# A change to a kernel

A Trainium2 kernel in raw Bass. Each change is traced through the code before it is run; then its result is given, and at the end why.

## The inputs

From the reference program:

~~~python
D_MODEL = 1024
BATCH = 1
SEQ = 512
DEPTH = 2
DEC_BATCH = 8
DEC_SEQ = 1
PAST_LEN = 1024
PAGE_SIZE = 128
ROPE_THETA = 10000.0
LN_EPS = 1e-5
NEG_INF = -1e30
ALPHA = (2 * DEPTH) ** 0.25
BETA = (8 * DEPTH) ** -0.25
N_EVEN = (DEPTH + 1) // 2
N_ODD = DEPTH // 2
WINDOW = 128
SWA_HEADS = 8
SWA_KV_HEADS = 2
SWA_HEAD_DIM = 64
SWA_GROUP = SWA_HEADS // SWA_KV_HEADS
RET_HEADS = 8
RET_DK = 64
RET_DV = 64
RET_CHUNK = 128
SWA_Q_W = SWA_HEADS * SWA_HEAD_DIM
SWA_KV_W = SWA_KV_HEADS * SWA_HEAD_DIM
RET_QK_W = RET_HEADS * RET_DK
RET_V_W = RET_HEADS * RET_DV
EVEN_SPLITS = (SWA_Q_W, SWA_KV_W, SWA_KV_W, RET_QK_W, RET_QK_W, RET_V_W, RET_V_W)
EVEN_IN_W = SWA_Q_W + 2 * SWA_KV_W + 2 * RET_QK_W + 2 * RET_V_W
EVEN_OUT_W = SWA_Q_W + RET_V_W
MLA_HEADS = 8
MLA_Q_RANK = 256
MLA_KV_RANK = 128
MLA_NOPE = 64
MLA_ROPE = 32
MLA_V = 64
MLA_IN_W = MLA_Q_RANK + MLA_KV_RANK + MLA_ROPE
MLA_ROW_W = MLA_KV_RANK + MLA_ROPE
Q_BLOCK = 128
N_MEM = 256
MEM_HEADS = 4
MOE_TOP_K = 2
~~~

The reference program's inputs, by name, type and shape:

~~~text
x_prompt: float32 [1, 512, 1024]
x_sample: float32 [8, 1, 1024]
mem_prompt: float32 [1, 256, 1024]
cache_swa_k: float32 [1, 8, 128, 2, 64]
cache_swa_v: float32 [1, 8, 128, 2, 64]
state_ret: float32 [1, 8, 8, 64, 64]
cache_mla: float32 [1, 80, 128, 160]
page_table: int32 [8, 8]
cache_mem_k: float32 [2, 8, 256, 4, 64]
cache_mem_v: float32 [2, 8, 256, 4, 64]
w_in_even: float32 [1, 1024, 2816]
swa_sink: float32 [1, 8]
ret_gn_g: float32 [1, 512]
ret_gn_b: float32 [1, 512]
w_out_even: float32 [1, 1024, 1024]
w_in_odd: float32 [1, 1024, 416]
mla_q_norm: float32 [1, 256]
mla_kv_norm: float32 [1, 128]
w_uq: float32 [1, 256, 768]
w_uk: float32 [1, 128, 8, 64]
w_uv: float32 [1, 128, 8, 64]
w_out_odd: float32 [1, 512, 1024]
w_mem_q: float32 [2, 1024, 256]
w_mem_k: float32 [2, 1024, 256]
w_mem_v: float32 [2, 1024, 256]
w_mem_o: float32 [2, 256, 1024]
moe_w_group: float32 [2, 1024, 4]
moe_b_group: float32 [2, 4]
moe_w_router: float32 [2, 1024, 16]
moe_b_router: float32 [2, 16]
moe_w_in: float32 [2, 16, 1024, 512]
moe_w_out: float32 [2, 16, 256, 1024]
ln_g: float32 [2, 3, 1024]
ln_b: float32 [2, 3, 1024]
~~~

## The kernel

This version passes the check below. Parts that the changes do not touch are left out, as marked.

~~~python
from contextlib import ExitStack
import numpy as np
import concourse.bass as bass
from concourse import mybir
F32 = mybir.dt.float32
I32 = mybir.dt.int32
U32 = mybir.dt.uint32
ALU = mybir.AluOpType
ACT = mybir.ActivationFunctionType
AX = mybir.AxisListType
P = 128
D = 1024
KD = D // P
SEQ = 512
DB = 8
T = SEQ + DB
HALF = T // 2
NT = 5
ROWS = [128, 128, 128, 128, 8]
# ... lines 20 to 24 left out
NE = 16
NPAGE = 8
ROW_W = 160
SLOTS = 5
ARENA = 20928
PIECE = 2048
EXTRA_SLOTS = 4
CLEAR_SLOTS = 2
LATE_SLOTS = 2
ALL_SLOTS = SLOTS + EXTRA_SLOTS + LATE_SLOTS
# ... lines 35 to 37 left out
BLOCKS_M = NE * CAP // P
NB = BLOCKS_M + SPILL
SCATTERED = (BLOCKS_M, BLOCKS_M - 2)
# ... lines 41 to 44 left out
LIMITS, TOKENS, UNFILLED, EPSILON, IOTA, OWN, SELECT, HEAD_CHUNK, SAMPLE_OF = 44, 52, 57, 58, 60, 192, 208, 16, 232
# ... lines 46 to 108 left out
    before = np.arange(NE)[None, :] < np.arange(NE)[:, None]
# ... lines 110 to 121 left out
def sliding_steps(n):
    out = [("S", 0), ("S", 1), ("W", 0)]
    for i in range(n):
        out += [("T", i)] + ([("S", i + 2)] if i + 2 < n else []) + [("W", i + 1), ("O", i)]
# ... lines 126 to 138 left out
def shared_before(i, t):
    return sum(not alone(n, t) for n in range(i))
# ... lines 141 to 158 left out
def memory_job(l, name, *rest):
    norm_of = {"y": ("y", 3 * l), "x": ("xT", 3 * l), "mo": ("y", 3 * l + 1), "xm": ("xT", 3 * l + 1), "kc": ("kcT", l), "ms": ("msS", l),
# ... lines 161 to 166 left out
PAGE_PE = keys("""pcT.0 pcT.1 pcT.2 pcT.3 pcT.4 pS.0 pcT.5 row.0 pcT.6 pcT.7 pS.1 row.1 pT.0 pTn.0 pT.1 pTn.1 pO.0 pO.1 pOt""")
PAGE_ACT = keys("""pcT.1 pcT.3 pcT.5 pcT.6 exp.0 exp.1 pT.0 pTn.0 pT.1 pTn.1 pO.0 pO.1""")
PAGE_DVE = keys("""pcT.0 pcT.2 pcT.4 max.0 pcT.7 scale.0 max.1 scale.1""")
GAIN_BLOCKS = 6
SP_REQUESTS = 5
def block_experts(b):
    return [(4 * b + q) // 3 for q in range(4)]
def first_block(e):
    return CAP * e // P
def last_block(e):
    return (CAP * e + CAP - 1) // P
def block_order():
    out = [("X", 0), ("H", 0), ("X", 1)]
    for b in range(BLOCKS_M):
        out += [("H", b + 1)] if b + 1 < BLOCKS_M else []
        out += [("T", b)]
        out += [("X", b + 2)] if b + 2 < BLOCKS_M else []
        out += [("Y", b)]
    return out
LATENT_ACT = keys("""xT.0 sq.1 sq.2 mkV xT.1 sq.3 oin.0 xT.2 oin.1 xT.3 sq.4 oinT.0 oin.2 xT.4 oinT.1 oin.3 oinT.2 oin.4 ukT oinT.3 oinT.4""")
LATENT_PE = [("xT", 2, 0), ("oin", 0), ("xT", 2, 1), ("oi2", 0), ("xT", 2, 2), ("oin", 1), ("xT", 2, 3), ("oinT", 0), ("oin", 2), ("xT", 2, 4), ("oinT", 1),
             ("oin", 3), ("oinT", 2), ("oin", 4), ("ukT",), ("qn", 0), ("oinT", 3), ("qn", 1), ("oinT", 4)]
# ... lines 189 to 195 stand in the diff
def psum_jobs():
    jobs = []
    jobs += [("xT", -1, t) for t in range(NT)]
    jobs += [("qa", j) for j in range(4)] + [("ka",), ("va",)]
    jobs += [("kaTok",), ("qr", 0)]
    for step, i in sliding_steps(len(SWA_BLOCKS)):
        jobs += SWA_WEAVE[i] if step == "W" else [("swa" + step, i)]
    jobs += SWA_SAMPLE
    for n in range(4):
        jobs += [("retS", n), ("retK", n)] + RET_WEAVE.get(("K", n), [])
        jobs += [("retO", n), ("retU", n)] + RET_WEAVE.get(("U", n), [])
        if n:
            jobs += [("retG", n - 1)]
    for l in range(DEPTH):
        if l == 1:
            jobs += [("mkv", 1, 0), ("mkv", 1, 1)] + [key for key in LATENT_PE if key[0] != "oi2"]
            jobs += [("qn", j) for j in (2, 3)]
            jobs += [("qrope", 0)]
            jobs += [("ql", h) for h in range(8)]
            for t in range(NT):
                jobs += ([("qrope", t)] if t else []) + ([("qrT", t - 1)] if t else [])
            jobs += [("qrT", 4)]
# ... lines 218 to 229 left out
def decoder_step(nc, io, outs):
# ... lines 231 to 235 left out
    W = []
    def last_of(key):
        return max(((*key, t) for t in range(NT)), key=lambda k: J[k])
    def piece(name, src, shape, last):
        W.append((name, src, shape, last))
# ... lines 241 to 248 left out
    for l in range(DEPTH):
# ... lines 250 to 266 left out
        for e in range(NE):
            first, last = first_block(e), last_block(e)
            for i in range(2):
                pieces.append((J[("moeH", l, first)], ("wi", l, e, i),
                               io["moe_w_in"][l, e].rearrange("(p k) n -> p k n", k=KD)[:, 4 * i:4 * i + 4, :],
                               (4, 512), ("moeH", l, last) if i else ("moeH half", l, last)))
            pieces.append((J[("moeY", l, first)], ("wo", l, e), io["moe_w_out"][l, e].rearrange("(k p) n -> p k n", p=P),
                           (2, 1024), ("moeY", l, last)))
        for first_use, *rest in sorted(pieces, key=lambda p: (p[0], p[1][-1] if p[1][0] == "wi" else 0)):
            piece(*rest)
        if l == 0:
            memory_pieces(1)
    WI = {w[0]: n for n, w in enumerate(W)}
    def order_of(last):
        return J[("moeH", *last[1:])] - 0.5 if last[0] == "moeH half" else J[last]
    PLACE, held = [], {}
    for n, (name, src, shape, last) in enumerate(W):
        slots = range(ALL_SLOTS if name[0] in ("wi", "wo") else SLOTS)
        if name in (("mk", 1), ("mv", 1)):
            slots = range(SLOTS, SLOTS + EXTRA_SLOTS)
        def free_from(q):
            released = order_of(W[held[q][-1]][3]) if q in held else -1
            if q >= SLOTS + EXTRA_SLOTS:
                return max(released, J[("rt", name[1])])
            return max(released, J[("lg", 0, NT - 2)]) if q >= SLOTS + CLEAR_SLOTS and name[1] == 0 else released
        slot = min(slots, key=free_from)
# ... lines 293 to 298 stand in the diff
        def sb(name, shape, dt=F32):
            return ctx.enter_context(nc.sbuf_tensor(name, shape, dt))
        def sem(name):
            return ctx.enter_context(nc.semaphore(name))
        PS = ctx.enter_context(nc.psum_tensor("PS", [P, 4, 1024], F32))
        ring = sb("ring", [P, SLOTS, PIECE])
        x = sb("x", [P, NT, D])
        xT = sb("xT", [P, KD, T])
        oT = xT
        ident = sb("ident", [P, P])
        cosf = sb("cosf", [P, T])
        sinf = sb("sinf", [P, T])
        rope_t = sb("rope_t", [P, NT, 64])
        band = sb("band", [P, 256])
        decay = sb("decay", [P, 8, P])
        qdec = sb("qdec", [P, 4, P])
        small = sb("small", [P, SMALL])
        lnc = sb("lnc", [P, 3 * DEPTH, 2, KD])
        route = qdec
        block_tokens = sb("block_tokens", [P, NB], U32)
        slot_dest = sb("slot_dest", [P, NB], U32)
        spill = sb("spill", [1, 1 + SPILL], I32)
        lnb = sb("lnb", [P, 2, D])
# ... lines 322 to 327 left out
        pT = sb("pT", [P, 2, 1024])
# ... lines 329 to 340 left out
        arena = sb("arena", [P, ARENA])
        at = [0]
        def part(*dims, at0=None):
            n = int(np.prod(dims))
            o = at[0] if at0 is None else at0
            if at0 is None:
                at[0] += n
                assert at[0] <= ARENA, at[0]
            v = arena[:, o:o + n]
# ... lines 350 to 386 left out
        Ss = pT[:, :, :].rearrange("p a (b c) -> p (a b c)", b=2).rearrange("p (b j e) -> p b j e", b=8, j=4)
        mem_tok = pbuf
        memF = (part(KD, 256, at0=0), pT[:, :, :].rearrange("p a (k q) -> p (a k) q", q=256))
# ... lines 390 to 396 left out
        assert at[0] <= ARENA - EXTRA_SLOTS * PIECE
# ... lines 398 to 436 left out
        slot_token = part(NB - SCATTERED[1])
        assert at[0] <= ARENA - EXTRA_SLOTS * PIECE
        y_front = part(3, 2, D, at0=4160)
        y_of = [y_front[:, t] for t in range(3)] + [pbuf, pT]
        centred_rows = [xT[:, :, :].rearrange("p k n -> p (k n)")[:, D * i:D * i + D] for i in range(4)] + [pT[:, 0, :]]
# ... lines 442 to 465 left out
        x_flat = xT[:, :, :].rearrange("p k n -> p (k n)")
        natr = x_flat[:, 0:2 * D]
        turned_pages = [pbuf[:, 0, :], pbuf[:, 1, :], x_flat[:, 2 * D:3 * D], pT[:, 0, :],
                        x_flat[:, 3 * D:4 * D], pT[:, 1, :], pbuf[:, 0, :], pbuf[:, 1, :]]
# ... lines 470 to 474 left out
        pTp = pT[:, :, :].rearrange("p a (g r) -> p a g r", g=NPAGE)
        names = ["mem_loaded", "const_in", "ident_in", "router_in", "sink_in", "gn_in", "cache_in",
                 "state_in", "newk_in", "kc_in", "vc_in", "odd_in", "ptab_in", "pages_in", "late_pages_in", "ln_in", "stored",
                 "var_ready", "rstd_ready", "x_ready", "last_ready", "swapped", "rope_done", "keys_copied", "negmax_ready", "probs_ready",
# ... lines 479 to 486 left out
        slot_landed = [sem(f"slot_landed{i}") for i in range(ALL_SLOTS)]
        x_in = [sem(f"x_in{t}") for t in range(NT)]
        xs_in = [sem(f"xs_in{i}") for i in range(3)]
        y_out = [sem(f"y_out{i}") for i in range(2)]
        y_in = [[sem(f"y_in{t}_{c}") for c in range(2)] for t in range(NT)]
        added = [sem(f"added{t}") for t in range(NT)]
        normed = [sem(f"normed{t}") for t in range(NT)]
        shared = [sem(f"shared{t}") for t in range(NT)]
        spill_s = [{n: sem(f"spill{l}_{n}") for n in ("weights_in", "xs_in", "pe", "act", "dve", "y_out", "steps", "table_in", "table", "tokens")} for l in range(DEPTH)]
        n_stored = [0]
        def pair(key):
            return PS[:, J[key] % 4, :]
        def full(eng, key):
            n = J[key]
            eng.wait_ge(pair_full[n % 4], n // 4 + 1)
        def free(ins, key):
            ins.then_inc(pair_free[J[key] % 4], 1)
        def taken(eng, key):
            n = J[key]
            eng.wait_ge(pair_free[n % 4], n // 4 + 1)
        def wait_normed(eng, i, t):
            eng.wait_ge(normed[t], i + 1)
# ... lines 509 to 532 stand in the diff
            return l * len(range(i % bufs, n, bufs)) + i // bufs + 1
        def filled_over(eng, l):
            taken(eng, ("table", l))
            return eng.value_load(spill[0:1, 0:1], min_val=0, max_val=SPILL)
        def spilled(eng, l):
            return eng.If(filled_over(eng, l) > 0)
        def request_pages(eng, b, signal):
            for i in range(b * NPAGE, b * NPAGE + NPAGE):
                r = eng.value_load(ptab[0:1, i:i + 1], min_val=0, max_val=79)
                page = io["cache_mla"][0, bass.ds(r, 1)].rearrange("o p r -> p (o r)")
                eng.dma_start(nat[:, i, :], page[:, 0:P]).then_inc(s[signal], 16)
                eng.dma_start(natr[:, 32 * i:32 * i + 32], page[:, P:ROW_W]).then_inc(s[signal], 16)
        def bank_pos(h):
            return 2 * (h % 2) + h // 2
        ATT = [("swa", i, b) for i, b in enumerate(SWA_BLOCKS)]
        ATT += [("mem0", i, b) for i, b in enumerate(MEM_BLOCKS)]
        ATT += [("mla", i, b) for i, b in enumerate(MLA_BLOCKS)]
        ATT += [("mem1", i, b) for i, b in enumerate(MEM_BLOCKS)]
        A0 = {}
        for n, (k, i, b) in enumerate(ATT):
            A0.setdefault(k, n)
        BLOCKS = {"swa": SWA_BLOCKS, "mem0": MEM_BLOCKS, "mem1": MEM_BLOCKS, "mla": MLA_BLOCKS}
        def att_key(kind, step, i):
# ... lines 556 to 559 left out
        def _(sp):
            def load(dst, src, signal):
                sp.dma_start(dst, src).then_inc(s[signal], 16)
            load(ident[:, :], io["c_ident"], "ident_in")
            for t in range(NT):
                src = io["x_prompt"][0, t * P:t * P + P] if t < 4 else io["x_sample"].rearrange("b s d -> (b s) d")
                sp.dma_start(x[0:ROWS[t], t, :], src).then_inc(x_in[t], 16)
            def released(n):
                last = W[n][3]
                if last[0] == "moeH half":
                    sp.wait_ge(s["half_hidden"], BLOCKS_M * last[1] + last[2] + 1)
                else:
                    full(sp, last)
            def load_piece(n):
                name, src, shape, last = W[n]
                slot, use, before = PLACE[n]
                if before is not None:
                    released(before)
                if name[0] in ("mk", "mv"):
                    pass
                elif slot >= SLOTS + EXTRA_SLOTS:
                    full(sp, ("rt", name[1]))
                elif slot >= SLOTS:
                    for t in (3, 4):
                        full(sp, ("y", 3 * name[1], t))
                    if name[1] == 0 and slot >= under_early_ln:
                        for t in range(NT):
                            wait_normed(sp, 1, t)
                        sp.wait_ge(xs_in[0], 16)
                    sp.wait_ge(s["states_out"], 16 * 2 * (DB + 1))
                    sp.wait_ge(s["stores_out"], 1)
                sp.dma_start(wview(name), src).then_inc(slot_landed[slot], 16)
            def spilled_weights(l, n):
                sem_ = spill_s[l]
                with spilled(sp, l):
                    for slot in range(3):
                        released(max(m for m in range(n) if PLACE[m][0] == slot))
                    for j in range(SPILL):
                        if j:
                            sp.wait_ge(sem_["pe"], PER_SPILL[l][0] * j)
                        e = sp.value_load(spill[0:1, 1 + j:2 + j], min_val=0, max_val=NE - 1)
                        sp.dma_start(ring[:, 0:2, :].rearrange("p a (k n) -> p (a k) n", n=512),
                                     io["moe_w_in"][l, bass.ds(e, 1)].rearrange("o (p k) n -> p (o k) n", k=KD)
                                     ).then_inc(sem_["weights_in"], 16)
                        sp.dma_start(ring[:, 2, :].rearrange("p (k n) -> p k n", k=2),
                                     io["moe_w_out"][l, bass.ds(e, 1)].rearrange("o (k p) n -> p (o k) n", p=P)
                                     ).then_inc(sem_["weights_in"], 16)
                    sp.wait_ge(sem_["pe"], PER_SPILL[l][0] * SPILL)
                    if l == 0:
                        sp.wait_ge(sem_["y_out"], 16 * SPILL)
            def expert_rows(l):
                for i in range(2):
                    sp.wait_ge(y_out[i], 16 * BLOCKS_M // 2 * (l + 1))
                for t in range(NT):
                    if t >= NT - 2:
                        full(sp, (("memF", 1, 1), ("mkv", 1, 1))[t - NT + 2])
                    for c in range(2):
                        first = c * T + t * P
                        sp.dma_start(y_of[t][0:ROWS[t], c, :], y_tok[l][first:first + ROWS[t], :]).then_inc(y_in[t][c], 16)
            def memory_cache(l):
                if l:
                    full(sp, ("uv", 3))
                    sp.wait_ge(s["rows_out"], 16 * NT)
                else:
                    full(sp, ("sO",))
                    sp.wait_ge(s["stores_out"], 1)
                    for par in range(2):
                        for b in range(DB):
                            sp.dma_start(ret_s[0, b].rearrange("(j t) k e -> t k j e", t=2)[par],
                                         Ss[par * 64:par * 64 + 64, b, :, :]).then_inc(s["states_out"], 16)
                        sp.dma_start(ret_p[0, 0].rearrange("(j t) k e -> t k j e", t=2)[par], S[par * 64:par * 64 + 64, :, :]
                                     ).then_inc(s["states_out"], 16)
                for b in range(DB):
                    load(Kc[:, b, :, :], io["cache_mem_k"][l, b].rearrange("(c p) h d -> p c (h d)", p=P), "kc_in")
                if l == 0:
                    sp.wait_ge(s["gated_ready"], 5)
                for b in range(DB):
                    load(Vc[:, b, :, :], io["cache_mem_v"][l, b].rearrange("(c p) h d -> p c (h d)", p=P), "vc_in")
            pages_before = WI[("out", 1, 0)]
            for n in range(len(W)):
                if W[n][0][0] == "mk":
                    full(sp, ("memT", 0, 3) if W[n][0][1] else ("swS",))
                    load(mem_tok[:, :, :], io["mem_prompt"][0].rearrange("(m p) d -> p m d", p=P), "mem_loaded")
                if W[n][0] == ("uk",):
                    spilled_weights(0, n)
                if n == pages_before:
                    sp.wait_ge(s["ptab_in"], 16)
                    sp.wait_ge(s["moe_done"], 1)
                    full(sp, ("oin", 4))
                    for b in range(SP_REQUESTS):
                        request_pages(sp, b, "pages_in")
                if W[n][0][0] == "mo":
                    memory_cache(W[n][0][1])
# ... lines 653 to 658 stand in the diff
                if n < NT - 1:
                    sp.wait_ge(s["last_ready"], n + 1)
                    sp.dma_start(dst, x[0:ROWS[t], t, :]).then_inc(s["x_stored"], 16)
                else:
                    for h in range(2):
                        sp.wait_ge(s["last_ready"], n + 1 + h)
                        sp.dma_start(dst[:, 512 * h:512 * h + 512], x[0:ROWS[t], t, 512 * h:512 * h + 512]).then_inc(s["x_stored"], 16)
            sp.wait_ge(s["x_stored"], 16 * (NT + 1))
        @block.gpsimd
        def _(pool):
            step = [0]
            def load(dst, src, signal):
                pool.dma_start(dst, src).then_inc(s[signal], 16)
            def store(dst, src):
                pool.dma_start(dst, src).then_inc(s["stored"], 16)
                n_stored[0] += 1
            def load_ln(i, into=lnb):
                load(into[:, 0, :], io["ln_g"][i // 3, i % 3].partition_broadcast(P), "ln_in")
                load(into[:, 1, :], io["ln_b"][i // 3, i % 3].partition_broadcast(P), "ln_in")
            n_rstd = [0]
            def power(v):
                n_rstd[0] += 1
                pool.wait_ge(s["var_ready"], n_rstd[0])
                pool.tensor_tensor(v, v, small[0:v.shape[0], 36:36 + v.shape[1]], ALU.pow).then_inc(s["rstd_ready"], 1)
            def gains(i, t):
# ... lines 684 to 690 left out
                full(pool, ("xT", i, t))
# ... lines 692 to 695 left out
                pool.tensor_tensor(x[0:r, t, :], x[0:r, t, :], lnb[0:r, 1, :], ALU.add).then_inc(s["x_ready"], 1)
# ... lines 697 to 701 left out
            def dispatch(l):
# ... lines 703 to 709 left out
                    pool.indirect_dma_start(xs[:, buf, :], None, x_rows[:, :],
                                            bass.IndirectOffsetOnAxis(ap=block_tokens[:, b:b + 1], axis=0)).then_inc(signal, 16)
                def rows_out(buf, b, signal):
                    pool.indirect_dma_start(y_tok[l][:, :], bass.IndirectOffsetOnAxis(ap=slot_dest[:, b:b + 1], axis=0), ybuf[:, buf, :], None,
                                            bounds_check=2 * T - 1, oob_is_err=False).then_inc(signal, 16)
                for b in range(3):
                    rows_in(b, b, xs_in[b])
                if l:
                    pool.wait_ge(s["cleared"], 16 * 9)
                for b in range(BLOCKS_M):
                    if b + 3 < BLOCKS_M:
                        full(pool, ("moeX", l, b))
                        rows_in(b % 3, b + 3, xs_in[b % 3])
                    if b < NT:
                        gains(3 * l + 1, b)
                    if b == NT:
                        pool.wait_ge(s["x_ready"], NT * (2 * l + 1))
                        load_ln(3 * l + 2)
                        if l == 0:
                            load(kvg[:, :], io["mla_kv_norm"][0].partition_broadcast(P), "odd_in")
                            pool.dma_start(qg[:, :], io["mla_q_norm"][0].rearrange("(k p) -> p k", p=P),
                                           allow_slow_non_contiguous=True).then_inc(s["odd_in"], 16)
# ... lines 732 to 747 stand in the diff
                    pool.wait_ge(sem_["tokens"], 1)
                    for j in range(SPILL):
                        if j:
                            pool.wait_ge(sem_["pe"], PER_SPILL[l][0] * j)
                        rows_in(0, BLOCKS_M + j, sem_["xs_in"])
                        if l == 0:
                            pool.wait_ge(sem_["act"], 3 * j + 3)
                            rows_out(0, BLOCKS_M + j, sem_["y_out"])
            load(cosf[:, :], io["c_cos"], "rope_in")
            load(sinf[:, :], io["c_sin"], "rope_in")
            landed(pool, ("ein", 0))
            load(band[:, :], io["c_band"], "const_in")
            load(sinkb[:, :], io["sink_by_bank"].partition_broadcast(P), "sink_in")
            for r0 in (0, 64):
                load(sinkr[r0:r0 + 64, :], io["sink_rows"].rearrange("(r o) -> r o", o=1), "sink_in")
            load(ptab[:, :], io["page_table"].rearrange("(o b) g -> o (b g)", o=1), "ptab_in")
            full(pool, ("qa", 0))
            load(small[:, :], io["c_small"], "const_in")
            load(decay[:, :, :], io["c_decay"], "const_in")
            load(qdec[:, :, :], io["c_qdec"], "const_in")
            load(rope_t[:, :, :], io["c_rope"], "const_in")
            for dst, name in ((Kw, "cache_swa_k"), (Vw, "cache_swa_v")):
# ... lines 770 to 792 left out
            for first in range(0, 2 * T, P):
                n = min(P, 2 * T - first)
                load(y_tok[1][first:first + n, :], io["c_zeros"][0:n, :], "cleared")
# ... lines 796 to 830 left out
            for l in range(DEPTH):
                if l == 1:
# ... lines 833 to 839 left out
                    pool.wait_ge(s["x_ready"], NT * 2)
# ... lines 841 to 854 left out
        def _(pe):
# ... lines 856 to 862 left out
            def unread_products(o, n, right=ident):
                for _ in range(n):
                    pe.matmul(o, ident[:, :], right[:, 0:o.shape[1]], start=True, stop=True)
            def transpose_x(i, t):
                key = ("xT", i, t)
# ... lines 868 to 887 left out
            def attention_steps(kind, score, apply):
# ... lines 889 to 905 left out
                def step_o(i):
# ... lines 907 to 910 left out
                    v = pT[:, (base + i) % 2, :].rearrange("p (c g q) -> p c g q", g=g, q=P)
                    close(apply(i, o, blocks[i], v), key)
                return {"S": step_s, "T": step_t, "O": step_o}
            def attention(kind, score, apply, order, between=None):
                steps = {**attention_steps(kind, score, apply), "W": between}
# ... lines 916 to 953 left out
            taken(pe, ("xT", -1, 4))
            xk = lambda k: xT[:, k, :]
# ... lines 956 to 962 left out
            def tokens(key, name, tiles, cols):
# ... lines 964 to 967 left out
                for n, t in enumerate(tiles):
                    for k in range(KD):
                        mm = pe.matmul(o[0:ROWS[t], n * width:n * width + width], xT[:, k, tile_cols(t)], w[:, k, cols],
# ... lines 971 to 979 left out
            def project(key):
                if key[0] in ("qr", "kr"):
                    chunks(key[0], 3 if key[0] == "qr" else 5, key[1])
                elif key[0] == "vgs":
                    o = open_(key)
                    for k in range(KD):
                        for q in range(4):
                            mm = pe.matmul(o[32 * q:32 * q + 8, 0:256], xT[:, k, tile_cols(4)], wview(("ein", 7 + q))[:, k, :],
# ... lines 988 to 1153 left out
            def state_output_back():
# ... lines 1155 to 1157 left out
                for par in range(2):
                    for i in range(2):
                        at_ = SAMPLE_OF + 8 * (2 * i + par)
                        mm = pe.matmul(o[0:8, 256 * par:256 * par + 256], small[:, at_:at_ + 8], o_state[:, i, :, :], start=(i == 0), stop=(i == 1))
# ... lines 1162 to 1192 left out
            def memory_stage(l):
# ... lines 1194 to 1196 left out
                def queries(t):
                    key = ("mq", l, t)
                    o = open_(key)
                    taken(pe, ("xT", 3 * l, t))
# ... lines 1201 to 1210 left out
                    for j in range(2):
                        for k in range(KD):
                            mm = pe.matmul(o[:, j * r:j * r + r], w[:, k, j * P:j * P + P], xT[:, k, tile_cols(t)], start=(k == 0), stop=(k == KD - 1))
# ... lines 1214 to 1295 left out
                def logits(t):
# ... lines 1297 to 1300 left out
                    taken(pe, ("xT", 3 * l + 1, t))
                    for k in range(KD):
                        q = k % 4
                        mm = pe.matmul(o[32 * q:32 * q + 32, 0:ROWS[t]], wr[:, l, k, :], xT[:, k, tile_cols(t)],
                                       start=(k < 4), stop=(k >= 4), **quarter(q))
                    close(mm, key)
                def logits_back(t):
                    key = ("rt", l)
                    o = open_(key) if t == 0 else pair(key)
                    if t == NT - 1:
                        taken(pe, ("xT", 3 * l + 1, t))
                        for k in range(KD):
                            pe.matmul(o[0:DB, t * 32:t * 32 + 20], xT[:, k, tile_cols(t)], wr[:, l, k, 0:20], start=(k == 0), stop=(k == KD - 1))
# ... lines 1314 to 1324 left out
            def experts(l):
# ... lines 1326 to 1396 left out
                def step_h(b):
# ... lines 1398 to 1404 left out
                    for c in range(2):
                        for e in sorted(set(of)):
# ... lines 1407 to 1414 left out
                def step_y(b):
# ... lines 1416 to 1418 left out
                    for e in sorted(set(of)):
# ... lines 1420 to 1434 left out
                with pe.If(spill_count > 0):
# ... lines 1436 to 1446 left out
                    win = ring[:, 0:2, :].rearrange("p a (k n) -> p (a k) n", n=512)
                    wout = ring[:, 2, :].rearrange("p (k n) -> p k n", k=2)
# ... lines 1449 to 1481 left out
            def held_blocks():
                pe.wait_ge(s["held_ready"], 2)
                for t in LAST_TILES:
# ... lines 1485 to 1487 left out
                    for i in range(2):
                        b = SCATTERED[1] + i
# ... lines 1490 to 1499 left out
            def latent_attention():
# ... lines 1501 to 1508 left out
                def oin(t, halves_of_it=range(2)):
                    key = ("oin", t)
                    if halves_of_it[0] == 0:
# ... lines 1512 to 1514 left out
                        taken(pe, ("xT", 2, t))
                    else:
                        o = pair(key)
                    for c in halves_of_it:
                        landed(pe, ("oin", c))
                        for k in range(4):
                            for q, cols in enumerate(LATENT_GROUPS if t == NT - 1 else [slice(0, 416)]):
                                mm = pe.matmul(o[32 * q:32 * q + ROWS[t], 0:cols.stop - cols.start], xT[:, 4 * c + k, tile_cols(t)],
# ... lines 1523 to 1546 left out
                steps = {"xT": transpose_x, "oin": lambda t: oin(t) if t else oin(t, [0]), "oi2": lambda t: oin(t, [1]), "oinT": oin_back, "ukT": latent_keys, "qn": lambda j: query_half(j, 0)}
# ... lines 1548 to 1646 left out
                def page_probs(i):
                    key = ("pT", i)
# ... lines 1649 to 1678 left out
                steps = {"pcT": page_latents, "pS": lambda i: open_(("pS", i)), "row": page_scores, "pT": page_probs,
# ... lines 1680 to 1699 left out
        def halves(ap):
            if ap.shape[1] == 1024:
# ... lines 1702 to 1710 left out
        def raw_gate(what, i):
            flat = xT[:, :, :].rearrange("p k n -> p (k n)")
# ... lines 1713 to 1720 left out
        def _(act):
# ... lines 1722 to 1730 left out
            def take_xT(i, tiles=range(NT)):
                for t in tiles:
                    r = ROWS[t]
                    if i >= 0:
                        key = ("xT", i, t)
                        full(act, key)
                        dst, src = lambda k: xT[:, k, tile_cols(t)], lambda k: pair(key)[:, chunk_cols(k, r)]
# ... lines 1738 to 1744 left out
                    take(("xT", i, t), xT[:, :, tile_cols(t)].rearrange("p (a k) q -> p a k q", a=2),
# ... lines 1746 to 1758 left out
            def take_memory(key):
# ... lines 1760 to 1762 left out
                elif key[0] == "mkv":
# ... lines 1764 to 1788 left out
            def take_projected(key):
                if key[0] == "qr":
                    swap(5 + key[1])
                elif key[0] == "kr":
                    swap(9 + key[1])
                elif key[0] == "vr":
                    i = key[1]
                    take(key, v_tok[:, 0:4, P + 256 * i:P + 256 * i + 256], lambda o: o.rearrange("p (t n) -> p t n", t=4))
                elif key[0] == "g":
# ... lines 1798 to 1815 left out
            def attention_steps(kind):
# ... lines 1817 to 1829 left out
                def probs_turned(i):
                    cols = blocks[i][2] * blocks[i][3]
                    take(att_key(kind, "T", i), pT[:, (base + i) % 2, 0:cols], lambda o: o[:, 0:cols])
                def outputs(i):
# ... lines 1834 to 1837 left out
                    elif kind == "swa":
# ... lines 1839 to 1883 left out
            for key in SWA_SAMPLE_ACT:
                if key[0] in ("vr", "g", "vgs"):
                    take_projected(key)
                elif key == ("raw",):
# ... lines 1888 to 1891 left out
                elif key == ("kwT",):
                    take(key, pbuf[:, 0, :], lambda o: o)
                elif key == ("swS",):
                    window_exps()
                elif key == ("swT",):
                    take(key, pTw, lambda o: o[:, 0:256].rearrange("p (i r) -> p i r", i=2))
                elif key == ("swO",):
# ... lines 1899 to 1902 left out
            for n in range(4):
                for at_ in ("K", "U"):
                    for key in RET_WEAVE.get((at_, n), []):
# ... lines 1906 to 1919 left out
            def memory_stage(l):
# ... lines 1921 to 1925 left out
                def queries(t):
                    r = ROWS[t]
                    at_ = 512 if t == NT - 1 else 0
                    take(("mq", l, t), qmT[:, :, tile_cols(t)], lambda o: o[:, at_:at_ + 2 * r].rearrange("p (c q) -> p c q", c=2))
# ... lines 1930 to 1965 left out
            def experts(l):
# ... lines 1967 to 1992 left out
                def step_y(b):
                    key = ("moeY", l, b)
                    if b >= 2:
                        act.wait_ge(y_out[b % 2], 16 * uses(BLOCKS_M, 2, l, b - 2))
# ... lines 1997 to 2013 left out
                with spilled(act, l):
                    per = PER_SPILL[l][0]
                    rows_at = spill_rows if l else ybuf[:, 0, :]
                    if l == 0:
                        act.wait_ge(y_out[0], 16 * uses(BLOCKS_M, 2, l, BLOCKS_M - 2))
                    act.wait_ge(sem_["tokens"], 1)
                    for j in range(SPILL):
# ... lines 2021 to 2025 left out
                        if j and l == 0:
                            act.wait_ge(sem_["y_out"], 16 * j)
                        act.activation(rows_at, PS[:, 2, :], ACT.Copy, scale=slot_gate[:, BLOCKS_M + j:BLOCKS_M + j + 1]).then_inc(sem_["act"], 1)
            def latent_attention():
# ... lines 2030 to 2061 left out
                steps = {"mkV": lambda: take_memory(("mkv", 1, 1)), "xT": lambda t: take_xT(2, range(t, t + 1)), "sq": spread, "oin": latent_squares, "oinT": back,
# ... lines 2063 to 2099 left out
                steps = {"pcT": page_latents, "exp": page_exps,
                         "pT": lambda i: take(("pT", i), pTp[:, i, :, :], lambda o: o.rearrange("p (g r) -> p g r", g=NPAGE)),
# ... lines 2102 to 2123 left out
        def _(dve):
# ... lines 2125 to 2369 left out
            def residual(i, t):
                r = ROWS[t]
                xt = x[0:r, t, :]
                if i == 3:
                    dve.wait_ge(s["x_ready"], NT + t + 1)
                elif i == 0:
# ... lines 2376 to 2378 left out
                if t == NT - 1:
                    for q in range(4):
                        xq = xt[:, 256 * q:256 * q + 256]
                        ins = dve.scalar_tensor_tensor(xq, xq, ALPHA, pair(key)[32 * q:32 * q + 8, 0:256], ALU.mult, ALU.add)
                    free(ins, key)
                else:
                    free(dve.scalar_tensor_tensor(xt, xt, ALPHA, pair(key)[0:r, :], ALU.mult, ALU.add), key)
# ... lines 2386 to 2397 left out
            def to_xT(i, t):
                key = ("xT", i, t)
                r = ROWS[t]
                full(dve, key)
                for k in range(SHARE, KD):
                    ins = dve.tensor_scalar(xT[:, k, tile_cols(t)], pair(key)[:, chunk_cols(k, r)], lnc[:, i, 0, k:k + 1],
                                            lnc[:, i, 1, k:k + 1], ALU.mult, ALU.add)
                ins.then_inc(shared[t], 1)
            def memory_stage(l):
# ... lines 2407 to 2414 left out
                def gains(t):
                    xt = x[0:ROWS[t], t, :]
                    full(dve, ("xT", 3 * l, t))
# ... lines 2418 to 2420 left out
                    link(dve.tensor_tensor(xt, xt, rows_of[0:ROWS[t], 0, :], ALU.mult))
                    link(dve.tensor_tensor(xt, xt, rows_of[0:ROWS[t], 1, :], ALU.add))
# ... lines 2423 to 2429 left out
            def first_add(i, t):
                r = ROWS[t]
                dve.wait_ge(s["x_ready"], NT * (2 * (i // 3)) + t + 1)
                dve.wait_ge(y_in[t][0], 16 * (i // 3 + 1))
# ... lines 2434 to 2436 left out
            def second_add(i, t):
                r = ROWS[t]
                total = sums[0:r, t % 3:t % 3 + 1]
                dve.wait_ge(y_in[t][1], 16 * (i // 3 + 1))
                link(dve.scalar_tensor_tensor(x[0:r, t, :], y_of[t][0:r, 1, :], 1.0, x[0:r, t, :], ALU.mult, ALU.add, accum_out=total))
                mean_of(t, t, total)
            def combine_latents(after):
                def finished(t):
                    r = ROWS[t]
                    scale = rstd[0:r, t, 0:1]
                    dve.wait_ge(s["root_ready"], t + 1)
                    link(dve.reciprocal(scale, scale))
                    dve.tensor_scalar(x[0:r, t, :], x[0:r, t, :], centre[0:r, t % 3:t % 3 + 1], scale, ALU.add, ALU.mult
                                      ).then_inc(normed[t], 1)
                steps = {"a": lambda t: first_add(2, t), "b": lambda t: second_add(2, t), "n": finished,
                         "x": lambda t: to_xT(2, t), "r": after}
                for key in COMBINE_DVE:
                    steps[key[0]](*key[1:])
            def combine_last():
                def summed(n):
                    t = LAST_TILES[n]
                    r = ROWS[t]
# ... lines 2459 to 2465 stand in the diff
                        taken(dve, key)
                    else:
                        for q in range(4):
                            xq = xt[:, 256 * q:256 * q + 256]
                            ins = dve.scalar_tensor_tensor(xq, pair(key)[32 * q:32 * q + r, 0:256], 1.0, xq, ALU.mult, ALU.add,
                                                           accum_out=rowmax[0:r, 0, q:q + 1])
                        free(ins, key)
                        taken(dve, key)
                        link(dve.tensor_reduce(total, rowmax[0:r, 0, :], AX.X, ALU.add))
                    mean_of(n, t, total)
                def centred_gain(n):
                    t = LAST_TILES[n]
                    r = ROWS[t]
                    dve.wait_ge(s["sum_ready"], NT + n + 1)
                    if n == 0:
                        dve.wait_ge(s["ln_in"], 32 * 6)
                    dve.scalar_tensor_tensor(centred_rows[n][0:r, :], x[0:r, t, :], centre[0:r, n % 3:n % 3 + 1], lnb[0:r, 0, :], ALU.add, ALU.mult
                                             ).then_inc(s["centred_ready"], 1)
                def finished(n):
                    t = LAST_TILES[n]
                    r = ROWS[t]
                    scale = rstd[0:r, t, 0:1]
# ... lines 2488 to 2498 left out
            lim, slot, place, kept, token_of, dest_of, gate_of = (pl[:, i] for i in range(7))
            gates = rs[:, 3:5, :].rearrange("p c t -> p (c t)")
            chosen = lambda v, n: v.unsqueeze(2).to_broadcast([P, 2 * NT, n])
            const = lambda first, n: small[:, first:first + n].unsqueeze(1).to_broadcast([P, 2 * NT, n])
            totals, spills, spills_before, spills_to = (per_e[:, i, :] for i in range(4))
            limits = small[:, LIMITS:LIMITS + STEPS]
            def router(l):
# ... lines 2506 to 2543 left out
                first = pair(key)[:, 0:NT * NE].rearrange("p (t e) -> p t e", t=NT)
                link(dve.tensor_tensor(sel, picks, first.unsqueeze(1).to_broadcast([P, 2, NT, NE]), ALU.mult))
                link(dve.tensor_reduce(slot, flat(sel), AX.X, ALU.add))
                dve.tensor_tensor(reach, chosen(slot, BLOCKS_M + 1), const(FIRST_OF_BLOCK, BLOCKS_M + 1), ALU.is_ge)
                link(dve.tensor_tensor(kept, slot, lim, ALU.is_lt))
# ... lines 2549 to 2553 left out
                link(dve.scalar_tensor_tensor(place, place, -float(P), slot, ALU.mult, ALU.add))
# ... lines 2555 to 2578 left out
                if l:
                    dve.tensor_copy(slot_token[:, 0:BLOCKS_M - SCATTERED[1]], tokens[:, SCATTERED[1]:])
# ... lines 2581 to 2599 left out
            def spilled_table(l):
# ... lines 2601 to 2606 left out
                rank, times, index, at_, any_ = (sp_pl[:, i] for i in range(5))
                step(dve.tensor_tensor(rank, slot, lim, ALU.subtract))
# ... lines 2609 to 2614 left out
                step(dve.scalar_tensor_tensor(at_, times, -float(CAP), rank, ALU.mult, ALU.add))
# ... lines 2616 to 2624 left out
                dve.tensor_tensor(hot_place, chosen(at_, P), const(IOTA, P), ALU.is_equal).then_inc(sem_["table_in"], 1)
# ... lines 2626 to 2628 left out
                if l:
                    step(dve.tensor_copy(slot_token[:, BLOCKS_M - SCATTERED[1]:], o[:, 0, :]))
# ... lines 2631 to 2633 left out
            def experts(l):
# ... lines 2635 to 2646 left out
                def features_back(b):
                    key = ("moeT", l, b)
                    full(dve, key)
                    if b >= 2:
                        full(dve, ("moeY", l, b - 2))
                    free(dve.tensor_copy(actT[:, b % 2, :, :], pair(key)[:, 0:256].rearrange("p (c q) -> p c q", c=2)), key)
                def tokens_of(dst, j, signal):
                    for t in range(NT):
                        ins = dve.tensor_scalar(dst[:, tile_cols(t)], small[:, IOTA:IOTA + ROWS[t]], float(P * t), slot_token[:, j:j + 1],
                                                ALU.add, ALU.is_equal)
                    ins.then_inc(signal, 1)
                key = ("moeX", l, 0)
                full(dve, key)
                for k in range(KD // 2, KD):
                    ins = dve.tensor_scalar(xsT[:, 0, k, :], pair(key)[:, k * P:k * P + P], lnc[:, 3 * l + 1, 0, k:k + 1],
                                            lnc[:, 3 * l + 1, 1, k:k + 1], ALU.mult, ALU.add)
                free(ins, key)
                gate_block(0)
                for b in range(BLOCKS_M):
                    features_back(b)
                    if b + 1 < BLOCKS_M:
                        gate_block(b + 1)
                    if l and b == 5:
# ... lines 2670 to 2675 stand in the diff
                    steps_s[0] += 1
                    dve.wait_ge(sem_["dve"], steps_s[0])
                with spilled(dve, l):
                    steps_s = [0]
                    per = PER_SPILL[l][0]
                    full(dve, ("moeY", l, BLOCKS_M - 1))
# ... lines 2682 to 2688 stand in the diff
                        steps_s[0] += 1
                        dve.wait_ge(sem_["pe"], per * j + 3)
                        if j:
                            dve.wait_ge(sem_["pe"], per * j)
                        dve.tensor_copy(actT[:, 0, :, :], PS[:, 3, 0:256].rearrange("p (c q) -> p c q", c=2)).then_inc(sem_["dve"], 1)
                        steps_s[0] += 1
                        if l:
                            tokens_of(spill_hot, 2 + j, sem_["dve"])
                            steps_s[0] += 1
                            for t in range(NT):
                                dve.wait_ge(sem_["pe"], per * j + 5 + t)
                                xt = x[0:ROWS[t], t, :]
                                dve.tensor_tensor(xt, PS[0:ROWS[t], t % 4, :], xt, ALU.add).then_inc(sem_["dve"], 1)
                                steps_s[0] += 1
            def latent_attention():
                dve.memset(qlS, 0.0)
                dve.memset(qrS, 0.0).then_inc(s["qrS_zero"], 1)
                def rotate(t):
                    key = ("qrope", t)
                    r = ROWS[t]
                    full(dve, key)
                    if t:
# ... lines 2711 to 2736 left out
                def gains(i):
                    if i == GAIN_BLOCKS:
                        dve.wait_ge(s["ln_in"], 32 * 3)
                    if i >= GAIN_BLOCKS:
                        t, c = divmod(i - GAIN_BLOCKS, 2)
                        xt = x[0:ROWS[t], t, :]
                        ins = dve.tensor_tensor(xt, xt, lnb[0:ROWS[t], c, :], (ALU.mult, ALU.add)[c])
                        if c:
                            ins.then_inc(s["x_ready"], 1)
# ... lines 2746 to 2797 left out
def kernel(**inputs):
# ... lines 2799 to 2816 left out
    for name, a in given.items():
        arrays[f"in_{name}_dram"] = a
        io[name] = nc.dram_tensor(f"in_{name}_dram", a.shape, _mybir.dt.from_np(a.dtype), kind="ExternalInput").ap()
    outs = [nc.dram_tensor(f"out_{i}_dram", shape, _mybir.dt.float32, kind="ExternalOutput").ap()
            for i, shape in enumerate(_OUTS)]
# ... lines 2822 to 2824 left out
~~~

## The check

Each version is built for the chip and then run in the instruction-level simulator with its race detector on. The run must end, and the outputs must be finite and agree with the reference within bounds. A version can fail by a data race, a semaphore race, a deadlock, NaN or inf, wrong values, a read of memory that it has not written, or a refusal by the build. The simulator fills memory that was never written with NaN and refuses most reads of bytes that still belong to an earlier tile.

## Change 1, to the kernel above

~~~diff
--- before.py
+++ after.py
@@ -189,7 +189,9 @@
 LATENT_GROUPS = [slice(0, P), slice(P, 2 * P), slice(2 * P, 3 * P), slice(3 * P, 416)]
 LATENT_ROWS = {2: [0], 3: [1], 4: [2, 3, 4]}
 LAST_TILES = [4, 0, 1, 2, 3]
-LAST_ADDS = [(4, 0), (0, 0), (1, 0), (4, 1), (0, 1), (2, 0), (1, 1), (3, 0), (2, 1), (3, 1)]
+LAST_LOADS = [(4, 0), (4, 1), (1, 0), (1, 1), (0, 0), (0, 1), (2, 0), (2, 1), (3, 0), (3, 1)]
+VECTOR_ADDS = [4, 0]
+POOL_ADDS = [1, 2, 3]
 LAST_DVE = [tuple(int(w) if w.isdigit() else w for w in word.split(".")) for word in
             "s.0 u.0 s.1 f.0 u.1 s.2 f.1 u.2 s.3 f.2 u.3 s.4 f.3 u.4 f.4".split()]
 COMBINE_DVE = keys("""a.0 b.0 a.1 n.0 b.1 x.0 a.2 b.2 n.1 a.3 n.2 x.1 b.3 x.2 n.3 r.2 a.4 b.4 x.3 n.4 r.3 x.4 r.4""")
@@ -293,6 +295,7 @@
         before = held.setdefault(slot, [])
         PLACE.append((slot, len(before), before[-1] if before else None))
         before.append(n)
+    LAST_SLOTS = sorted((q for q in held if q < SLOTS + EXTRA_SLOTS), key=lambda q: order_of(W[held[q][-1]][3]))[0:NT - 1]
     x_rows = nc.dram_tensor("x_rows", (T, D), F32, kind="Internal").ap()
     y_tok = [nc.dram_tensor(f"y_tok{l}", (2 * T, D), F32, kind="Internal").ap() for l in range(DEPTH)]
     with ExitStack() as ctx:
@@ -509,24 +512,25 @@
         def chunk_cols(k, r):
             c = 512 * (k // SHARE) + (k % SHARE) * r
             return slice(c, c + r)
+        def slot_view(slot, size):
+            if slot < SLOTS:
+                return ring[:, slot, 0:size]
+            if slot < SLOTS + EXTRA_SLOTS:
+                at_ = ARENA - (SLOTS + EXTRA_SLOTS - slot) * PIECE
+                return arena[:, at_:at_ + size]
+            at_ = (slot - SLOTS - EXTRA_SLOTS) * PIECE
+            return xT[:, :, :].rearrange("p k n -> p (k n)")[:, at_:at_ + size]
         def wview(name):
             n = WI[name]
             shape, slot = W[n][2], PLACE[n][0]
-            size = int(np.prod(shape))
-            if slot < SLOTS:
-                v = ring[:, slot, 0:size]
-            elif slot < SLOTS + EXTRA_SLOTS:
-                at_ = ARENA - (SLOTS + EXTRA_SLOTS - slot) * PIECE
-                v = arena[:, at_:at_ + size]
-            else:
-                at_ = (slot - SLOTS - EXTRA_SLOTS) * PIECE
-                v = xT[:, :, :].rearrange("p k n -> p (k n)")[:, at_:at_ + size]
+            v = slot_view(slot, int(np.prod(shape)))
             if len(shape) == 2:
                 v = v.rearrange("p (a b) -> p a b", a=shape[0])
             return v
         def landed(eng, name):
             n = WI[name]
             eng.wait_ge(slot_landed[PLACE[n][0]], 16 * (PLACE[n][1] + 1))
+        last_y = [slot_view(q, PIECE).rearrange("p (c d) -> p c d", c=2) for q in LAST_SLOTS] + [pT]
         under_early_ln = SLOTS + (early_ln_end - 16 * P - (ARENA - EXTRA_SLOTS * PIECE)) // PIECE
         assert under_early_ln == SLOTS + CLEAR_SLOTS
         def uses(n, bufs, l, i):
@@ -653,6 +657,13 @@
                 load_piece(n)
                 if W[n][0] == ("uq",):
                     expert_rows(0)
+            for i in range(2):
+                sp.wait_ge(y_out[i], 16 * sum(SCATTERED) // 2)
+            for t, c in LAST_LOADS:
+                if c == 0 and t < NT - 1:
+                    released(held[LAST_SLOTS[t]][-1])
+                first = c * T + t * P
+                sp.dma_start(last_y[t][0:ROWS[t], c, :], y_tok[1][first:first + ROWS[t], :]).then_inc(y_in[t][c], 16)
             spilled_weights(1, len(W))
             for n, t in enumerate(LAST_TILES):
                 dst = y_prompt[0, t * P:t * P + P] if t < 4 else y_sample.rearrange("b s d -> (b s) d")
@@ -732,16 +743,14 @@
                     if b < SCATTERED[l]:
                         taken(pool, ("moeY", l, b))
                         rows_out(b % 2, b, y_out[b % 2])
-                def add_rows(t, c):
-                    first = c * T + t * P
-                    if c:
-                        pool.wait_ge(added[t], 16)
-                    pool.dma_start(x[0:ROWS[t], t, :], y_tok[1][first:first + ROWS[t], :], accum_op=ALU.add).then_inc(added[t], 16)
                 if l:
-                    for i in range(2):
-                        pool.wait_ge(y_out[i], 16 * sum(SCATTERED) // 2)
-                    for t, c in LAST_ADDS:
-                        add_rows(t, c)
+                    for t in POOL_ADDS:
+                        xt = x[0:ROWS[t], t, :]
+                        for c in range(2):
+                            pool.wait_ge(y_in[t][c], 16 * 2)
+                            if c:
+                                pool.wait_ge(added[t], 1)
+                            pool.tensor_tensor(xt, xt, last_y[t][0:ROWS[t], c, :], ALU.add).then_inc(added[t], 1)
                 sem_ = spill_s[l]
                 with spilled(pool, l):
                     full(pool, ("moeX", l, BLOCKS_M - 1))
@@ -2459,7 +2468,7 @@
                     xt = x[0:r, t, :]
                     total = sums[0:r, n % 3:n % 3 + 1]
                     key = ("cmb", t)
-                    dve.wait_ge(added[t], 32)
+                    dve.wait_ge(added[t], 2)
                     full(dve, key)
                     if t < NT - 1:
                         free(dve.scalar_tensor_tensor(xt, pair(key)[0:r, :], 1.0, xt, ALU.mult, ALU.add, accum_out=total), key)
@@ -2670,6 +2679,15 @@
                         taken(dve, ("table", l))
                         for i in range(2):
                             tokens_of(held_rows[:, i, :], i, s["held_ready"])
+                if l:
+                    for t in VECTOR_ADDS:
+                        xt = x[0:ROWS[t], t, :]
+                        dve.wait_ge(s["x_ready"], NT * 3 + t + 1)
+                        for c in range(2):
+                            dve.wait_ge(y_in[t][c], 16 * 2)
+                            if c:
+                                dve.wait_ge(added[t], 1)
+                            dve.tensor_tensor(xt, xt, last_y[t][0:ROWS[t], c, :], ALU.add).then_inc(added[t], 1)
                 sem_ = spill_s[l]
                 def link_spilled(ins):
                     ins.then_inc(sem_["dve"], 1)
@@ -2682,7 +2700,7 @@
                     spilled_table(l)
                     if l:
                         for t in range(NT):
-                            dve.wait_ge(added[t], 32)
+                            dve.wait_ge(added[t], 2)
                     for j in range(SPILL):
                         dve.wait_ge(sem_["act"], 3 * j + 2)
                         gated_units(PS[:, 1, :], ex[:, 0, :], gate_up[:, 0, :], link_spilled).then_inc(sem_["dve"], 1)
~~~

### Trace

1. The hunks in order.
   - Constants: `LAST_ADDS` goes. `LAST_LOADS`, `VECTOR_ADDS = [4, 0]` and `POOL_ADDS = [1, 2, 3]` arrive.
   - `LAST_SLOTS`: four slots below 9, chosen by earliest last release.
   - `slot_view` is factored out of `wview`, and `last_y` holds four slot views plus `pT`.
   - SP: waits on `y_out`, then ten loads into `last_y`, each incrementing `y_in[t][c]`, placed before `spilled_weights(1, ...)`.
   - Pool: accumulating DMAs into `x` become `tensor_tensor` adds for tiles 1, 2, 3, incrementing `added[t]` by 1.
   - `combine_last`: the wait on `added[t]` goes from 32 to 2.
   - DVE `experts(1)`: adds for tiles 4 and 0, after waits on `x_ready`, `y_in` and `added`.
   - DVE spill branch: the wait on `added[t]` goes from 32 to 2.

2. Does the `slot_view` refactor shift any weight? Slots 0 to 4 give `ring[:, slot, 0:size]`. Slots 5 to 8 give arena offset 20928 - (9 - slot) * 2048, so slot 5 starts at 12736 and slot 8 at 18880. Slots 9 and 10 give flat `xT` offsets 0 and 2048. Each formula matches the removed text, so the weights stay put. For `last_y`, PIECE = 2048 viewed as (2, 1024) fits the two row sets of a tile, and `pT` is [P, 2, 1024]. Slots 9 and 10 are excluded, so `last_y` does not overlap the `xT` rows of `centred_rows`.

3. Are the `y_in` counts right? `expert_rows(0)` adds 16 to each `y_in[t][c]`. The printed calls show `expert_rows(0)` only, and the new loop adds another 16. The total of 32 equals `16 * 2`, and the first 16 was waited for in layer 0. Each semaphore has one new DMA, so a partial count cannot reach 32.

4. Does the SP read `y_tok[1]` after it is written? `block_experts` packs four 32-row groups per block, three to an expert, which agrees with CAP = 96. BLOCKS_M is then 16 * 96 / 128 = 12, and `SCATTERED` = (12, 10). The wait is `16 * 22 // 2` = 176 on each of two semaphores: six layer 0 blocks and five layer 1 blocks each give 11 * 16 = 176. This is the full count, and the removed pool wait had the same value. `y_tok[1]` was cleared before the scatters through `cleared`. Blocks 10 and 11 go through `held_blocks` instead.

5. Are the slots free when loaded? `LAST_LOADS` has c = 0 before c = 1 for every tile. For t = 0..3, `released(held[LAST_SLOTS[t]][-1])` runs at c = 0 and waits for PE's last use of that slot's weight. Tile 4 goes to `pT` without its own release, but the `y_out` counts follow layer 1 expert blocks, which PE issues after the memory attention that reads `pT`. The homes of `held_rows`, `spill_rows` and `spill_hot` are in left-out lines.

6. Are the pool adds legal and ordered? Both inputs and the output are SBUF, with no PSUM operand. Pool passes `pool.wait_ge(s["x_ready"], NT * (2 * l + 1))` = 15 at b == 5, so its own gains are complete before its adds. Within a tile, c = 1 waits `added[t] >= 1`, and the final count is 2. That matches the new waits of 2 in `combine_last` and the spill branch. Pool and DVE handle disjoint tiles.

7. Do the DVE adds start? The line is `dve.wait_ge(s["x_ready"], NT * 3 + t + 1)`. For the first trip, t = 4, it asks for 15 + 5 = 20. For the second, t = 0, it asks for 16. Which increments can supply these values?
   - Layer 0 `gains(1, t)` on pool: each ends with one `then_inc(s["x_ready"], 1)`, so five. `NT * (2 * 0 + 1)` = 5 at b == NT agrees. `first_add(2, t)` waits `NT * 0 + t + 1`, so these are values 1 to 5.
   - DVE latent `gains`: for i from 6, one increment when c = 1 for each tile, giving 6 to 10. `residual(3, t)` waits `NT + t + 1`, 6 to 10, and pool waits `NT * 2` = 10 before going on in layer 1.
   - Layer 1 `gains(4, b)` for b = 0..4 on pool: values 11 to 15. Pool's wait at b == 5 is 15, and it protects `lnb` before `load_ln(5)`.

8. Could anything printed push it above 15? The memory-stage DVE gains use `link(...)`, not `x_ready`; were they counted, the layer 0 numbers in step 7 would all be five too high for their waits to protect anything. The new adds increment `added`, not `x_ready`. The final normalisation uses `centred_gain` and `finished`, which follow `added[t] >= 2`. Even an `x_ready` increment there would sit behind the blocked adds. By the code's own formula in `first_add`, `NT * (2 * (i // 3)) + t + 1`, tile t of layer 1 is ready at `NT * 2 + t + 1`, so tile 4 at 15 and tile 0 at 11. The new line asks for one whole round more.

9. What follows from it? DVE stops at tile 4 with `x_ready` at 15 and 20 demanded. `added[4]` stays 0, so `combine_last` for n = 0, t = 4 is never reached. `last_ready` never rises, and SP waits in its final output loop. Pool can finish tiles 1 to 3, but none of those increments releases DVE. The wait sits outside the spill `If`, so no data avoids it.

10. The remaining place is `spilled_weights(1, ...)`. It writes ring slots 0, 1 and 2 after waiting for weight readers only, with no wait on `added`. If `LAST_SLOTS` holds one of these and a spill occurs, the weights race with the row loads and the adds. The Trainium skill's page "DMA: Bandwidth & Descriptors" states that DMAs through one queue are not ordered in completion, so issue order on SP does not cover it. The slot assignment depends on left-out pieces, and the branch on the routing, so this remains only possible.

11. Weighing: the unreachable `x_ready` threshold is met on every schedule, whether or not a token spills. The possible ring race needs both a spill and a particular slot choice. The remaining doubt is a further `x_ready` increment in left-out lines, which the printed counts 5, 10 and 15 speak against. The forecast is that the run stops with DVE waiting for 20 on a semaphore that ends at 15.

Verdict before the run: it deadlocks (chance of passing: 8 in 100).

### Result

The version deadlocked.

~~~text
DeadlockException: Deadlock detected!
simulate(): machine quiescent with 17 timeline(s) still parked — deadlock:
  The program has branches, so an instruction said to be still to come may never run.
  Core 0: DVE is stuck at I-13103 (EventSemaphore, just before kernel.py:2690): x_ready (Sem119) is 15 and must be >= 20. Everything found on this core that adds to it has run; DVE I-12547 (TensorTensor, kernel.py:2761) is the last in program order.
  Core 0: PE is stuck 
~~~

## Trying a fix

Step 7 found this fault: in the message, `x_ready` at 15 is the end of Pool's layer 1 gains, and 20 is `NT * 3 + t + 1` for tile 4. The base must be `NT * 2`. The message is cut after "PE is stuck".

~~~diff
--- before.py
+++ after.py
@@ -2683,5 +2683,5 @@
                     for t in VECTOR_ADDS:
                         xt = x[0:ROWS[t], t, :]
-                        dve.wait_ge(s["x_ready"], NT * 3 + t + 1)
+                        dve.wait_ge(s["x_ready"], NT * 2 + t + 1)
                         for c in range(2):
                             dve.wait_ge(y_in[t][c], 16 * 2)
~~~

Tile 4 now waits for 15 and tile 0 for 11, exactly the counts at which their layer 1 gains are finished, so both adds start ordered after Pool's writes and `added` reaches 2. The deadlock hid everything later. The main risk is a spill whose weights enter ring slots 0 to 2 while `last_y` rows there are still being read; it needs a particular slot choice and routing, so a pass remains more likely. Chance of passing: 77 in 100.

The patched version passed the check.

The run confirms that 15 and 11 are reachable and that both DVE adds then complete; the patched version was not run on a chip. The patch cures the fault and gives up no part of the change. It does not show that a spill occurred or that `LAST_SLOTS` holds a ring slot from 0 to 2. `spilled_weights(1, ...)` would still need a wait on `added` there.

## Why change 1 failed

The code's own count decides the case: tile t of layer 1 is ready at `NT * 2 + t + 1`, as `first_add` has it. Before the change Pool issued the adds itself, after its own wait for 15 at `b == NT`, so DVE needed no such wait. A chip would hang too: the Trainium skill's page "Debugging Trainium Hangs" names an unsatisfiable semaphore wait as a cause.

The trace in hindsight. The forecast was right. Step 7 decided it with the rounds 5, 10 and 15 against a demand of 20, and step 9 named tile 4 as the place where DVE stops.

Step 8 looked only at printed lines, and step 11 left open a further increment in left-out ones; the message settles that, since it gives 15 after everything found that adds to `x_ready` has run.

Step 10's doubt, `spilled_weights(1, ...)` loading over rows in ring slots 0 to 2 while adds still read them, is not settled. The patched version keeps those lines, and its pass does not show whether `LAST_SLOTS` holds such a slot or a spill occurred.

To carry over. When a change adds a wait on a running counter shared by several rounds, count every increment up to that point and compare with an existing wait for the same event, here `NT * (2 * l + 1)` for the whole layer, before trusting the new multiple.
